# A change to a kernel

A Trainium2 kernel in raw Bass. Each change is traced through the code before it is run; then its result is given, and at the end why.

## The inputs

From the reference program:

~~~python
D_MODEL = 1024
BATCH = 1
SEQ = 512
DEPTH = 1
D_MIX = D_MODEL
D_REC = D_MIX // 2
D_ATT = D_MIX - D_REC
N_LRU_BLOCKS = 8
LRU_BLOCK = D_REC // N_LRU_BLOCKS
LRU_C = 8.0
CONV_WIDTH = 4
HEAD_DIM = 64
N_HEADS = D_ATT // HEAD_DIM
DILATED_PATTERNS = ((128, 1), (512, 4), (2048, 16))
ROPE_THETA = 10000.0
NORM_EPS = 1e-6
NEG_INF = -1e30
D_IN_PROJ = 2 * D_REC + 4 * D_ATT
SPLIT_IDX = (D_REC, 2 * D_REC, 2 * D_REC + D_ATT, 2 * D_REC + 2 * D_ATT, 2 * D_REC + 3 * D_ATT)
GRID_W = 64
CTX_LEN = 256
N_BRANCH = 3
BRANCH_WIDTH = D_MODEL // 2
POOL_WINDOWS = (2, 4, 8, 16)
POOL_GROUPS = len(POOL_WINDOWS)
POOL_GROUP_DIM = BRANCH_WIDTH // POOL_GROUPS
DIFF_HEAD_DIM = 64
DIFF_HEADS = BRANCH_WIDTH // (2 * DIFF_HEAD_DIM)
DIFF_V_DIM = 2 * DIFF_HEAD_DIM
DIFF_QK_WIDTH = DIFF_HEADS * 2 * DIFF_HEAD_DIM
DIFF_V_WIDTH = DIFF_HEADS * DIFF_V_DIM
ROPE_AXIS_FREQS = DIFF_HEAD_DIM // 4
Q_BLOCK = 128
RWKV_HEAD = 64
RWKV_HEADS = BRANCH_WIDTH // RWKV_HEAD
DECAY_LORA = 64
def setup_inputs(seed=0):
    out = dict(first_inputs(seed))
    for name, value in second_inputs(seed + 1).items():
        if name != "x":
            out[name + "_2"] = value
    return out
def setup_inputs(seed=0):
    import zlib
    import numpy as np
    out = dict(_drawn_inputs(seed))
    spreads = {}
    factors = {'conv_b': 3.531,
     'b_rg_a': 8.0,
     'b_rg_x': 8.0,
     'norm1_g_2': 4.24,
     'norm2_g_2': 3.234,
     'pool_scale_2': 3.405,
     'q_norm_g_2': 8.0,
     'k_norm_g_2': 8.0,
     'lambda_qk_2': 4.548,
     'subln_g_2': 27.596,
     'decay_w2_2': 6.55,
     'aaa_a0_2': 2.711,
     'aaa_a2_2': 3.628,
     'k_k_2': 22.417,
     'k_a_2': 3.399,
     'gn_w_2': 43.028,
     'gn_b_2': 64.0}
    for name, (base, spread) in spreads.items():
        noise = np.random.default_rng([zlib.crc32(name.encode()), seed]).standard_normal(out[name].shape)
        drawn = base * np.exp(spread * noise) if base else spread * noise
        out[name] = jnp.asarray(drawn.astype(out[name].dtype))
    for name, factor in factors.items():
        out[name] = (out[name] * factor).astype(out[name].dtype)
    return out
~~~

## The kernel

This version passes the check below. Parts that the changes do not touch are left out, as marked.

~~~python
import math
from contextlib import ExitStack
import numpy as np
import concourse.bass as bass
from concourse import mybir
F = mybir.dt.float32
I32 = mybir.dt.int32
U32 = mybir.dt.uint32
ALU = mybir.AluOpType
ACT = mybir.ActivationFunctionType
AX = mybir.AxisListType.X
D = 1024
# ... lines 13 to 61 left out
    def up(self, *name):
        self.n += 16
        self.at[name] = self.n
        return self.sem, 16
# ... lines 66 to 73 left out
    def wait_ge(self, *tokens):
        for sem, value in tokens:
            if value > self.seen.get(id(sem), 0):
                self.seen[id(sem)] = value
                self.e.wait_ge(sem, value)
# ... lines 79 to 102 left out
    def dma(self, out, in_, signal, by_element=False):
        if by_element:
            self.e.dma_start(out, in_, allow_slow_non_contiguous=True).then_inc(*signal)
        else:
            self.e.dma_start(out, in_).then_inc(*signal)
# ... lines 108 to 155 left out
    def mm(self, out, lhs, rhs, start, stop):
        return self.ends(self.e.matmul(out, lhs, rhs, start=start, stop=stop))
# ... lines 158 to 165 left out
    def take(self, ring, *name):
        i = self.turn.get(ring, 0)
        self.turn[ring] = i + 1
        banks = ring[i % len(ring)]
        banks = banks if isinstance(banks, tuple) else (banks,)
        tokens = [t for b in banks if self.who[b] is not None for t in self.freed.get(self.who[b], ())]
        for b in banks:
            self.who[b] = name
        if len(banks) == 1:
            self.place[name] = self.tile[:, banks[0], :]
        else:
            self.place[name] = self.tile[:, banks[0]:banks[-1] + 1, :].rearrange("p a b -> p (a b)")
        return tokens
# ... lines 179 to 193 left out
            self.step()
class Arena:
    def __init__(self, tile, n, top=0):
        self.t, self.n, self.top = tile, n, top
    def get(self, w, dt=None, **dims):
        a = self.t[:, self.top:self.top + w]
        self.top += w
        assert self.top <= self.n, (self.top, self.n)
        if dt is not None:
            a = a.bitcast(dt)
        if dims:
            names = " ".join(dims)
            a = a.rearrange(f"p ({names}) -> p {names}", **dims)
        return a
def bc(ap, n):
    return ap.unsqueeze(2).broadcast_to([128, ap.shape[1], n])
def bm(ap, n):
    return ap.unsqueeze(1).broadcast_to([128, n, ap.shape[1]])
ALL8 = (0, 1, 2, 3, 4, 5, 6, 7)
MBANK = ((7,), (0,))
GBANK = (5,)
BRBANK = (0, 1, 3, 4, 5, 7)
LBANK = (0, 1, 2, 3, 4, 5, 6)
ABANK = (1, 2, 3, 4)
OBANK = (5, 6)
YTBANK = (5,)
STRIO = ((0, 1, 2), (3, 4, 5))
TBANK = (6,)
YBANK = (7,)
XBANK = (2, 3, 4, 5)
FIRSTBANK = (7,)
FBANK = (0, 1)
class Stream:
    def __init__(self, bufs, counts, order):
        self.bufs, self.counts = bufs, counts
        self.slot = {c: n % len(bufs) for n, c in enumerate(order)}
        self.before = {c: order[n - len(bufs)] for n, c in enumerate(order) if n >= len(bufs)}
    def buf(self, c):
        return self.bufs[self.slot[c]]
    def count(self, c):
# ... lines 234 to 240 stand in the diff
kn1.00 u1.10 x2.00 gate p1.01 kn1.10 x2.10 gate p1.11 u2.00 gate x3.00 gate u3.00 gate x4.00 gate u2.10 u4.00 gate x5.00 gate x3.10 u5.00 gate gate
g1.01 s.000 u3.10 gate m.000 g2.01 gv.001 x4.10 a.001 x1.01 gate u4.10 kn0.01 s.001 u1.01 x5.10 kn1.01 gate u5.10 p1.02 g1.11 s.100 m.001 y.00 g2.11
x2.01 gate m.100 gv.010 x1.11 a.010 gv.101 kn0.11 a.101 u1.11 u2.01 kn1.11 gate x3.01 p1.12 u3.01 gate x4.01 gate x2.11 gate s.101 u4.01 u2.11 gate
m.101 x3.11 y.10 x5.01 gate gv.110 u5.01 a.110 u3.11 gate gate g1.02 s.010 x4.11 gate m.010 g2.02 gate gv.011 u4.11 a.011 x1.02 x5.11 kn0.02 s.011
gate u5.11 u1.02 kn1.02 g1.12 co.02 s.110 m.011 y.01 g2.12 m.110 x2.02 gate gv.111 gv.020 a.111 a.020 x1.12 kn0.12 s.111 p1.03 u1.12 m.111 y.11 gate
gv.120 u2.02 a.120 gate x3.02 gate u3.02 kn1.12 co.12 gate x2.12 x4.02 gate p1.13 u4.02 gate u2.12 x5.02 gate x3.12 u5.02 gate g1.03 s.020 u3.12 gate
m.020 gate g2.03 gate gv.021 x1.03 a.021 x4.12 kn0.03 u1.03 gate s.021 u4.12 kn1.03 co.03 x5.12 x2.03 gate u5.12 p1.04 g1.13 s.120 m.021 y.02 m.120
x1.13 gv.030 gate u2.03 a.030 u1.13 gv.121 gate a.121 x3.03 g2.13 s.121 gate m.121 y.12 kn0.13 gv.130 kn1.13 a.130 co.13 u3.03 x2.13 gate p1.14 x4.03
gate u2.13 u4.03 gate x3.13 x5.03 gate u3.13 u5.03 gate gate gate g1.04 s.030 x4.13 gate m.030 g2.04 gate u4.13 gv.031 x1.04 a.031 x5.13 kn0.04 gate
u5.13 s.031 u1.04 g1.14 s.130 kn1.04 co.04 gate m.130 x1.14 p1.05 gv.131 u1.14 a.131 m.031 y.03 g2.14 x2.04 gv.040 gate a.040 s.131 kn0.14 kn1.14
u2.04 gate co.14 m.131 x3.04 y.13 p1.15 u3.04 gv.140 gate a.140 x4.04 x2.14 gate u2.14 u4.04 gate x5.04 gate u5.04 gate gate x3.14 g1.05 u3.14 s.040
gate m.040 g2.05 gate x4.14 gv.041 u4.14 a.041 x1.05 x5.14 gate kn0.05 s.041 gate u5.14 u1.05 kn1.05 g1.15 s.140 co.05 x2.05 m.041 m.140 g2.15 y.04
gv.141 x1.15 a.141 kn0.15 gv.050 u1.15 s.141 a.050 kn1.15 gate co.15 x2.15 u2.05 m.141 x3.05 gate u2.15 y.14 x3.15 u3.05 gv.150 gate f.04 a.150 u3.15 x4.05 f.14
gate x4.15 gate gate gate u4.15 u4.05 f.04 x5.15 f.14 gate u5.15 x5.05 gate s.150 u5.05 gate s.050 m.150 gate gv.151 m.050 a.151 gate gv.051
s.151 a.051 gate s.051 m.151 y.15 end.1 m.051 gate y.05 end.0 gate gate gate
"""
VECTOR_STEPS = """
a.000 ls.00 a.100 p2.00 p3.00 ls.10 g1.00 p2.10 p3.10 g2.00 g1.10 x1.00 g2.10 u1.00 x1.10 u1.10 x2.00 x2.10 ls.01 u2.00 x3.00 p2.01 u3.00 p3.01 x4.00
ls.11 u4.00 u2.10 x5.00 p2.11 p3.11 x3.10 u5.00 g1.01 u3.10 m.000 g2.01 x4.10 x1.01 u4.10 u1.01 x5.10 u5.10 g1.11 m.001 g2.11 m.100 x1.11 x2.01 ls.02
u1.11 u2.01 x3.01 p2.02 u3.01 p3.02 x4.01 x2.11 ls.12 u4.01 u2.11 m.101 x5.01 x3.11 p2.12 p3.12 u5.01 u3.11 g1.02 m.010 x4.11 g2.02 u4.11 x5.11 x1.02
u5.11 u1.02 g1.12 m.110 m.011 g2.12 x2.02 co.02 x1.12 u1.12 m.111 ls.03 u2.02 p2.03 x3.02 p3.03 u3.02 x2.12 x4.02 co.12 u4.02 ls.13 x5.02 u2.12 x3.12
u5.02 p2.13 p3.13 g1.03 m.020 g2.03 u3.12 x1.03 x4.12 u1.03 u4.12 co.03 x5.12 x2.03 u5.12 g1.13 m.021 ls.04 x1.13 m.120 u1.13 u2.03 p2.04 p3.04 g2.13
m.121 x3.03 co.13 u3.03 x2.13 x4.03 ls.14 u2.13 u4.03 x3.13 x5.03 p2.14 p3.14 u5.03 u3.13 g1.04 x4.13 m.030 g2.04 u4.13 x5.13 x1.04 u5.13 u1.04 g1.14
co.04 m.130 x1.14 u1.14 ls.05 m.031 g2.14 x2.04 p2.05 p3.05 u2.04 co.14 m.131 x3.04 u3.04 ls.15 x4.04 x2.14 p2.15 u4.04 x5.04 p3.15 u5.04 u2.14 x3.14
g1.05 m.040 u3.14 g2.05 x4.14 u4.14 x5.14 x1.05 u5.14 u1.05 g1.15 m.140 x2.05 m.041 g2.15 y.04 x1.15 f.04 u1.15 f.04 co.05 co.15 x2.15 u2.05 m.141
x3.05 u2.15 f.04 y.14 x3.15 u3.05 f.14 x4.05 u3.15 f.14 x4.15 f.04 f.14 f.14 f.04 f.14 u4.15 x5.15 u4.05 u5.15 x5.05 u5.05 m.150 m.050 y.15 m.151
end.1 y.05 m.051 end.0
"""
SCALAR_STEPS = """
w.00 p1.00 gate p2.00 w.10 p1.10 gate p2.10 gate a.000 kn.00 kn.10 w.01 gate p1.01 p2.01 w.11 p1.11 gate a.100 p2.11 gate s.000 a.001 kn.01 s.001 w.02
p1.02 s.100 gate a.010 kn.11 p2.02 w.12 p1.12 a.101 gate s.101 p2.12 a.110 gate s.010 a.011 kn.02 s.011 s.110 gate a.111 a.020 s.111 w.03 p1.03 p2.03
kn.12 a.120 gate w.13 p1.13 p2.13 gate s.020 a.021 gate kn.03 s.021 w.04 p1.04 s.120 y.02 p2.04 a.121 a.030 s.121 gate y.12 kn.13 a.130 w.14 p1.14
p2.14 gate s.030 gate a.031 kn.04 s.130 s.031 w.05 p1.05 p2.05 a.131 gate a.040 s.131 kn.14 y.03 y.13 w.15 p1.15 p2.15 a.140 gate s.040 gate a.041
kn.05 s.041 s.140 a.141 kn.15 s.141 a.050 gate f.04 a.150 f.14 gate f.04 f.14 gate s.150 s.050 a.151 s.151 end.1 a.051 gate s.051 end.0 gate
"""
def steps(text):
    for s in text.split():
        name, at = (s.split(".") + [""])[:2]
        yield (name, *map(int, at), *[0] * (3 - len(at)))
def build(nc, T_):
# ... lines 281 to 283 left out
    mods2 = internal("mods2", (2, 6144))
    xd = internal("xd", (128, 4096))
    kd = [internal(f"kd{i}", (128, w)) for i, w in enumerate((2048, 3072, 3072))]
    gd = internal("gd", (24, 128, 512))
    brd = internal("brd", (2, 128, 2048))
    fd = internal("fd", (S, D))
    out_rows = T_["out"].rearrange("o s d -> (o s) d")
    out_d = T_["out"].rearrange("o (t p) d -> p (o t) d", p=128)
    x_in = T_["x"].rearrange("o (t p) d -> p (o t) d", p=128)
    ctx_in = T_["ctx_2"].rearrange("o (t p) d -> p (o t) d", p=128)
    fdv = fd.rearrange("(t p) d -> p t d", p=128)
    ctx = ExitStack()
    with ctx:
        A_ = ctx.enter_context(nc.sbuf_tensor("arena", [128, NCOL], F))
        PSUM = ctx.enter_context(nc.psum_tensor("psum", [128, 8, 512], F))
        def sem(n):
            return ctx.enter_context(nc.semaphore(n))
        T, V, A, G, Y = Line(sem("s_pe"), False), Line(sem("s_dve"), True), Line(sem("s_act"), True), \
            Line(sem("s_pool"), True), Line(sem("s_sp"), False)
        ps = Psum(PSUM)
        counts = []
        def dma(name):
            counts.append(Count(sem("d_" + name)))
            return counts[-1]
        d_par, d_cst, d_x, d_bias, d_lnc, d_pos, d_wbd, d_na = [
            dma(n) for n in ("par", "cst", "x", "bias", "lnc", "pos", "wbd", "na")]
        d_mod = [dma(f"mod{i}") for i in range(5)]
        d_g1, d_n1, d_n3, d_tb, d_xd, d_br, d_rw, d_gn = [
            dma(n) for n in ("g1", "n1", "n3", "tb", "xd", "br", "rw", "gn")]
        d_xb, d_re0, d_re1, d_rt, d_rc, d_out = [
            dma(n) for n in ("xb", "re0", "re1", "rt", "rc", "out")]
        d_fd = [dma("fd0"), dma("fd1")]
        d_rope, d_pw = dma("rope"), dma("pw")
        d_half = {(NP - 1, q): dma(f"half{q}") for q in (2, 3, 4, 5)}
        d_xg, d_yo = [dma("xg0"), dma("xg1")], [dma("yo0"), dma("yo1")]
        d_xgo, d_yoo = [dma("xgo0"), dma("xgo1")], [dma("yoo0"), dma("yoo1")]
        d_sp, d_kr, d_gw = [dma(f"sp{i}") for i in range(3)], [dma("kr0"), dma("kr1")], [dma(f"gw{i}") for i in range(3)]
        d_b4 = [dma("b40"), dma("b41")]
        d_gs, d_gl = dma("gs"), [dma(f"gl{i}") for i in range(8)]
        d_ah, d_ap, d_aq, d_ae = [dma("ah0"), dma("ah1")], [dma("ap0"), dma("ap1")], dma("aq"), dma("ae")
# ... lines 324 to 329 stand in the diff
        P = {n: par[:, a:b] for n, (a, b) in COLS.items()}
        ident, ones = C["ident"], C["ones"]
        mark0 = ar.top
        X, HT = ar.get(4096, t=4, d=1024), ar.get(4096, k=8, s=512)
        base = ar.top
        r0 = ar.get(4096)
        sg = r0[:, 0:24]
        bsum = ar.get(14 * 128)
        mrow = [ar.get(128) for _ in range(3)]
        small1, sq1 = ar.get(64), ar.get(1024)
        mods = small1[:, 40:56]
        ht1 = [r0[:, 1024 * i:1024 * (i + 1)] for i in range(4)]
        XA, XC = ar.get(2064, m=4, s=516), ar.get(2048, m=4, s=512)
        half_in = [r0[:, 2048 * i:2048 * i + 2048].rearrange("p (k n) -> p k n", k=4) for i in range(2)]
        sums_v = [bsum[:, 512 * i:512 * i + 512] for i in range(3)] + [sq1[:, 512 * i:512 * i + 512] for i in range(2)]
        piece_in = [A_[:, NCOL - 4096 + 1024 * i:NCOL - 3072 + 1024 * i].rearrange("p (k n) -> p k n", k=2) for i in range(2)]
        sums_p = [A_[:, NCOL - 2048 + 512 * i:NCOL - 1536 + 512 * i] for i in range(2)]
        chunk_in = A_[:, NCOL - 4096:NCOL].rearrange("p (k n) -> p k n", k=8)
        dead = Arena(A_, 0, ar.top)
        GA, QT, KT = [ar.get(2048, m=4, s=512) for _ in range(3)]
        VN, GB = [ar.get(2048, t=4, s=512) for _ in range(2)]
        tm = [ar.get(512) for _ in range(6)]
        LNC = ar.get(LNC_N)
        COS, SIN = ar.get(512), ar.get(512)
        quarter_in = [A_[:, t0:t0 + 1024].rearrange("p (k n) -> p k n", k=2) for t0 in (*[ar.top - 1024 - LNC_N - 3072 + 1024 * i for i in range(3)], ar.top - 1024)]
        dead.n = ar.top
        lws, nbb, st1, nst = ar.get(32), ar.get(512), ar.get(64), ar.get(64)
        posb, ang, rk, ru = tm[0].bitcast(I32), tm[1], tm[2], tm[3]
        lw = [lws[:, 4 * i:4 * i + 4] for i in range(8)]
        wbd, Sb3, Pb3, sqj = ar.get(1024), ar.get(512), ar.get(512), ar.get(512)
        sl = [r0[:, 512 * i:512 * (i + 1)] for i in range(8)]
        Sb, Pb, PTb, YB = [*sl[0:2], Sb3], [sl[2], sl[3], Pb3], sl[4:6], sl[6:8]
        arow = [ar.get(128) for _ in range(5)]
        YBT = XA.rearrange("p m s -> p (m s)")[:, 0:2048].rearrange("p (m s) -> p m s", m=4)
        G1, np_, gsc, shc, n1, gs1, sh1, sq2 = [dead.get(1024) for _ in range(8)]
        msb, ht2 = [dead.get(1024) for _ in range(2)], [dead.get(1024) for _ in range(2)]
        CX = dead.get(2048, t=2, d=1024)
        HCT = r0[:, 0:2048].rearrange("p (k s) -> p k s", k=8)
        ar.top = base + 2048
        small = ar.get(64)
# ... lines 370 to 405 left out
        wb = lambda c: Arena(A_, 4096 * W.slot[c] + 4096, 4096 * W.slot[c])
# ... lines 407 to 438 left out
        c4 = lambda n: slice(128 * n, 128 * n + 128)
# ... lines 440 to 445 left out
        gt = [HT[:, i, :] for i in range(8)]
        early = W.buf(42)[:, 0:2048].rearrange("p (m s) -> p m s", m=4)
# ... lines 448 to 483 left out
        rest += [ar.get(4096), HT.rearrange("p k s -> p (k s)")]
# ... lines 485 to 492 left out
        j0 = len(MAIN_CHUNKS) % 3
        ebufs = [EB0, *rest[0:2], wbufs[j0], B01.rearrange("p b m s -> p (b m s)"), EB10, wbufs[(j0 + 1) % 3], wbufs[(j0 + 2) % 3],
                 rest[2], rest[3], X.rearrange("p t d -> p (t d)")]
        def used(n):
            return [c for p in range(n + 1) for c in [(p, q) for q in range(4 if p < n else 0)] + [(p - 1, q) for q in (4, 5) if p]]
        USED = used(NP - 1) + [(NP - 1, q) for q in range(6)]
        WE = Stream(ebufs, [dma(f"we{i}") for i in range(11)], USED)
        WO = Stream(ebufs[0:6], [dma(f"wo{i}") for i in range(6)], used(NO))
        hl = lambda k: HT[:, k, :]
        hc = lambda k: HCT[:, k, :]
        wk = lambda c: W.buf(c).rearrange("p (k n) -> p k n", k=8)
        wq = lambda c: W.buf(c).rearrange("p (k n) -> p k n", k=4)
        q4 = lambda b: b.rearrange("p (q s) -> p q s", q=4)
        def load(c):
            if c in W.before:
                Y.wait_ge(T["w", W.before[c]])
            Y.dma(W.buf(c), T_["w"][c], W.count(c).up("w", c))
        def modulation_blocks(b, w, ks):
            for k in ks:
                for t in range(4):
                    T.mm(b[32 * t:32 * t + 32, 0:128], cs[:, k, :], w[:, k, c4(t)], k == 0, k == 7)
        def modulation_row(j):
            T.wait_ge(V["cs"], W.landed(j), *ps.take(ALL8, "mr", j))
            modulation_blocks(ps["mr", j], wk(j), range(8))
            T.then_inc("w", j)
        def modulation_columns(j):
            T.wait_ge(A["mr", j], d_cst["cst"], *ps.take(ALL8, "mc", j))
            T.tr(ps["mc", j][:, 0:128], mrow[j % 3], ident)
            T.then_inc("mc", j)
        def turn8(name, n, h, ring):
            for half in range(2):
                T.wait_ge(*ps.take(ring, name, n, half))
                b = ps[name, n, half]
                for q in range(4):
                    T.tr(b[:, c4(q)], h[:, c4(4 * half + q)], ident)
                T.then_inc(name, n, half)
        def turn8_act(name, n, dst, i):
            A.wait_ge(T[name, n, 0])
            A.act(dst[:, 0:4, c4(i)], q4(ps[name, n, 0]), ACT.Copy).then_inc(name, n, 0)
            ps.free(A.last(), name, n, 0)
        def turn8_dve(name, n, dst, i):
# ... lines 534 to 557 stand in the diff
                if j == 3:
                    A.wait_ge(T["mc", 0])
                A.act(mrow[j % 3], ps["mr", j][:, 0:128], ACT.Copy).then_inc("mr", j)
                ps.free(A.last(), "mr", j)
            A.wait_ge(d_par["par"])
            A.act(sg, par[:, 0:24], ACT.Sigmoid).then_inc("cs_sg")
            A.wait_ge(d_x["x"])
            for i in range(4):
                A.act(sq1, X[:, i, :], ACT.Square, accum_out=small1[:, i:i + 1])
            A.wait_ge(V["eps"])
            A.act(small1[:, 12:16], small1[:, 0:4], ACT.Sqrt, bias=eps[:, 0:1], scale=1.0 / D).then_inc("sq1")
# ... lines 569 to 579 stand in the diff
                    A.act(HT[:, k, :], HT[:, k, :], ACT.Identity, scale=mods[:, 8 + k:9 + k], bias=mods[:, k:k + 1])
                A.then_inc("ht", j)
        def pre_vector():
            def columns(j):
                o = mods[:, 4 * j:4 * j + 4]
                V.wait_ge(T["mc", j])
                V.tt(o, ps["mc", j][:, 0:128].rearrange("p (t v) -> p t v", t=4)[:, :, 0], P["b_mod"][:, 4 * j:4 * j + 4], ALU.add)
                ps.free(V.last(), "mc", j)
            V.zero(eps[:, 0:1], value=EPS)
            V.zero(eps[:, 1:2], value=GN_EPS)
            V.zero(eps[:, 2:3], value=0.0).then_inc("eps")
            V.zero(cs)
            V.zero(cs[:, 0, 16:17], value=1.0)
            V.wait_ge(A["cs_sg"], d_par["par"])
            V.tt(cs[:, :, 0:3].rearrange("p k v -> p v k"), sg.rearrange("p (v k) -> p v k", v=3),
                 par[:, 0:24].rearrange("p (v k) -> p v k", v=3), ALU.mult).then_inc("cs")
            V.wait_ge(A["sq1"])
            V.rec(small1[:, 24:28], small1[:, 12:16])
            for i in range(4):
# ... lines 599 to 608 stand in the diff
                for k in (4 * j - 8, 4 * j - 6):
                    V.ts(HT[:, k, :], HT[:, k, :], mods[:, 8 + k:9 + k], mods[:, k:k + 1], ALU.mult, ALU.add)
# ... lines 611 to 617 stand in the diff
            load(9)
            load(10)
            for n in (2, 3, 4, 5, 6):
                half_load(n)
            load(11)
            for n in range(7, 12):
                half_load(n)
            chunk_load(6)
            Y.wait_ge(V["rope1", 9, 3])
            quarters_load(14)
            load(12)
            load(13)
            chunk_load(7)
            chunk_load(8)
            quarters_load(15)
            chunk_load(9)
        def proj1_gpsimd():
            G.wait_ge(T["w", 2])
            G.dma(posb, T_["positions"][0, :].partition_broadcast(128), d_pos.up("pos"))
            G.dma(wbd, T_["w_rg"], d_wbd.up("wbd"))
# ... lines 638 to 649 stand in the diff
                        T.mm(b, HT[:, k, c4(m)], w[:, k, :], k == 0, k == 7)
# ... lines 651 to 657 stand in the diff
            for q in range(4):
                last = A.act(out[32 * q:32 * q + 32], in_[32 * (q ^ 1):32 * (q ^ 1) + 32], ACT.Copy)
            return last
        def proj1_scalar():
            for t, (c, m) in enumerate(PROJ1):
                if t == 1:
                    A.wait_ge(V["ang"])
                    A.act(COS, ru, ACT.Sin)
                    A.act(SIN, ang, ACT.Sin).then_inc("sincos")
                    A.wait_ge(V["lw1"])
                    A.act(lw[2], lw[1], ACT.Exp).then_inc("lw2")
                b = ps["p1", c, m]
                if c not in (8, 9):
                    A.wait_ge(T["p1", c, m])
                if c == 6:
                    A.act(XA[:, m, 4:516], b, ACT.Copy).then_inc("xa", m)
                    ps.free(A.last(), "p1", c, m)
                elif c == 7:
                    A.act(GA[:, m, :], b, ACT.Sigmoid).then_inc("ga", m)
                elif c in (8, 9):
                    A.wait_ge(T["p1", c, m])
                    if (c, m) > (8, 1):
                        A.wait_ge(V["rope1", c, m - 2] if m > 1 else V["rope1", 8, m + 2])
                    halves_swapped(tm[m % 2], b).then_inc("rot1", c, m)
                elif c == 10:
                    A.wait_ge(V["yan"])
                    A.act(VN[:, m, :], b, ACT.Copy).then_inc("v1", m)
                    ps.free(A.last(), "p1", c, m)
                lru_scalar(t)
        def proj1_vector():
            def rotate(c, m):
                o, turned_ = (QT if c == 8 else KT)[:, m, :], tm[m % 2]
                yield
                V.wait_ge(A["rot1", c, m])
                V.tt(o, ps["p1", c, m], COS, ALU.mult)
                ps.free(V.last(), "p1", c, m)
                V.tt(turned_, turned_, SIN, ALU.mult)
                V.tt(o, o, turned_, ALU.add).then_inc("rope1", c, m)
            V.ts(lw[0], P["lam"], -1.0, None, ALU.mult)
            V.tt(lw[1], P["lam"], lw[0], ALU.min).then_inc("lw1")
# ... lines 698 to 749 left out
        def half_load(n):
            if n > 1:
                Y.wait_ge(V["half", n - 2])
            else:
                Y.wait_ge(T["mc", 3])
            Y.dma(half_in[n % 2].rearrange("p k n -> p (k n)"), T_["w"][ada_chunk(BY_VECTOR[n // 2]), :, 2048 * (n % 2):2048 * (n % 2) + 2048],
                  d_ah[n % 2].up("half", n))
        def quarters_load(j):
            if j == 15:
                Y.wait_ge(V["half", 13])
            for q in range(4):
                Y.dma(quarter_in[q].rearrange("p k n -> p (k n)"), T_["w"][ada_chunk(j), :, 1024 * q:1024 * q + 1024], d_aq.up(j, q))
        def piece_load(n):
            if n > 1:
                G.wait_ge(V["piece", n - 2])
            G.dma(piece_in[n % 2].rearrange("p k n -> p (k n)"), T_["w"][ada_chunk(16 + n // 4), :, 1024 * (n % 4):1024 * (n % 4) + 1024],
                  d_ap[n % 2].up("piece", n))
        def chunk_load(j):
            if j > 6:
                Y.wait_ge(T["ada", j - 1])
            Y.dma(chunk_in.rearrange("p k n -> p (k n)"), T_["w"][ada_chunk(j)], d_ae.up(j))
        def ada_rows_vector(n):
            j, k = BY_VECTOR[n // 8], n % 8
            if j < 14:
                w = half_in[n // 4 % 2][:, k % 4, :]
                if k % 4 == 0:
                    V.wait_ge(d_ah[n // 4 % 2]["half", n // 4])
# ... lines 777 to 794 left out
            if k % 4 == 3:
                V.then_inc("half", n // 4)
# ... lines 797 to 802 left out
        def ada_tensor(j, ring):
            v, = ADA_VECTORS[j]
            T.wait_ge(V["half", 2 * BY_VECTOR.index(j) + 1], *ps.take(ring, "ada", j))
# ... lines 806 to 824 left out
        def lru_gpsimd():
            G.dma(nbb, T_["norm_att"].partition_broadcast(128), d_na.up("na"))
            G.dma(mods1, T_["bias1"], d_bias.up("mods1"))
            G.dma(mods2, T_["bias2"], d_bias.up("mods2"))
            for j in ADA[:12]:
                if j == 6:
                    G.wait_ge(V["yan"], *mods_stored(5))
                    G.dma(G1, mods1[2048:3072].partition_broadcast(128), d_g1.up("g1"))
                    G.dma(np_, T_["norm_post"].partition_broadcast(128), d_g1.up("np"))
# ... lines 834 to 838 left out
        def lru_tensor(t):
            m = t - 1
            if 0 <= m < 4:
                for j in range(2):
                    T.wait_ge(V["xc", m], d_wbd["wbd"], *ps.take(ALL8, "gate", m, j))
                    T.mm(ps["gate", m, j], wbd[:, c4(4 * j + m)], XC[:, m, :], True, True).then_inc("gate", m, j)
            if t == 9:
                T.wait_ge(*ps.take(ALL8, "rs"))
                for m in range(4):
                    T.wait_ge(A["rsq", m])
                    T.mm(ps["rs"], ones, squares[m], m == 0, m == 3)
                T.then_inc("rs")
# ... lines 851 to 919 left out
        def att_tensor():
# ... lines 921 to 925 left out
            def gate_rows(i, k):
                if k == 0:
                    T.wait_ge(W.landed(11), *ps.take(MBANK[i % 2], "p1", 11, i))
                T.mm(ps["p1", 11, i], HT[:, k, c4(i)], wk(11)[:, k, :], k == 0, k == 7)
# ... lines 930 to 1044 left out
        def out1_sync():
            row = lambda v, i: mods2[v, i * 1024:(i + 1) * 1024].partition_broadcast(128)
            Y.wait_ge(T["pv1", 31], V["yb", 3], V["yan"], A["yr", 3], *mods_stored(9))
            Y.dma(CX, ctx_in, d_n1.up("cx"))
            Y.dma(shc, row(1, 0), d_n1.up("shc"))
            Y.dma(gsc, row(1, 1), d_n1.up("gsc"))
            Y.dma(n1, T_["norm1_g_2"].partition_broadcast(128), d_n1.up("n1"))
            Y.dma(sh1, row(0, 0), d_n3.up("sh1"))
            Y.dma(gs1, row(0, 1), d_n3.up("gs1"))
        def out1_tensor():
            ps.turn[ALL8] = 1
            T.wait_ge(V["yan"])
            for i in range(4):
                for hf in range(2):
                    if (i, hf) == (1, 1):
                        att_gated_tensor(3)
                    T.wait_ge(W.landed(12 + hf), V["ybt", i], *ps.take(ALL8, "mix", i, hf))
                    w, b = wk(12 + hf), ps["mix", i, hf]
# ... lines 1063 to 1067 left out
                for n in TURNS.get(i, ()):
                    T.wait_ge(V["h2", n])
                    turn8("f2", n, ht2[NORMS.index(n) % 2], ALL8)
            T.wait_ge(W.landed(26), A["f2", 2, 0], V["f2", 2, 1])
            for m in range(2):
                T.wait_ge(*ps.take(ALL8, "p2", "pool", m))
                for k in range(8):
                    T.mm(ps["p2", "pool", m][:, 0:384], wk(26)[:, k, c4(m)], HT[:, k, 0:384], k == 0, k == 7)
            T.wait_ge(V["h2", 3])
            turn8("f2", 3, ht2[1], ALL8)
            T.mark("end1")
        def turned(n):
            return (HT, n) if n < 4 else (HCT, n - 4)
        def out1_scalar():
# ... lines 1082 to 1100 left out
            turn8_act("f2", 3, HT, 3)
            A.mark("end1")
        def out1_vector():
# ... lines 1104 to 1133 left out
            turn8_dve("f2", 3, HT, 3)
# ... lines 1135 to 1139 left out
        before = {b: a for a, b in zip([("start", 0)] + TILES2, TILES2)}
# ... lines 1141 to 1145 left out
        def proj2_sync():
            for c in (26, 27, 28, 29):
                load(c)
        def proj2_gpsimd():
            G.wait_ge(T["pv1", 31], V["ybt", 3], A["yr", 3])
            G.dma(TB, T_["ropes"], d_rope.up("rope"))
            G.dma(PW, T_["pool_w_2"][0].rearrange("g c d -> c g d"), d_pw.up("pw"))
            G.wait_ge(*end1())
            G.dma(lqb, T_["lambda_qk_2"][0].rearrange("a b -> (a b)").partition_broadcast(128), d_tb.up("lq"))
            G.dma(SUB, T_["subln"].partition_broadcast(128), d_tb.up("sub"))
# ... lines 1156 to 1162 left out
        def proj2_tensor():
            def pooled(m):
                yield
                T.wait_ge(V["pool", m], d_pw["pw"], *ps.take(ALL8, "pw", m))
                T.mm(ps["pw", m], PW[:, m, :], pt[(m + 1) % 2][:, 0:512], True, True).then_inc("pw", m)
            def normed(n, m):
                yield
                w = wide(n)
                T.wait_ge(A["sq", n, m], *ps.take(ALL8, "bs", n, m))
# ... lines 1172 to 1174 left out
            for n, m in TILES2:
                c = CHUNK2[n]
                begun = n == "pool" and m < 2
                if not begun:
                    T.wait_ge(W.landed(c), *ps.take(ALL8, "p2", n, m))
                w, b = wk(c), ps["p2", n, m][:, 0:wide(n)]
                for k in range(8):
                    if begun:
                        T.mm(b[:, 384:512], w[:, k, c4(m)], HT[:, k, 384:512], k == 0, k == 7)
# ... lines 1184 to 1191 left out
                if (n, m) in ADA_SUMS:
                    ada_tensor(ADA_SUMS[n, m], ALL8)
# ... lines 1194 to 1232 left out
        def proj2_vector():
# ... lines 1234 to 1270 left out
            for n, m in TILES2:
# ... lines 1272 to 1275 left out
                if before[n, m] in ADA_SUMS:
                    ada_vector(ADA_SUMS[before[n, m]])
# ... lines 1278 to 1298 left out
        def diff_tensor():
# ... lines 1300 to 1304 left out
            def entry(fi, ks):
                if ks[0] == 0:
                    T.wait_ge(W.landed(30), *ps.take(FBANK if fi else FIRSTBANK, "p3", fi))
                for k in ks:
                    T.mm(ps["p3", fi], wk(30)[:, k, c4(fi)], hl(k), k == 0, k == 7)
# ... lines 1310 to 1312 left out
            for x in range(NX + 3):
                if x < NX:
                    i, h = IT2[x]
                    T.wait_ge(*ps.take(STRIO, "s2", x))
                    for mp, at, keys in ((0, 0, slice(0, 512)), (1, 768, slice(0, 256)), (1, 1024, slice(256, 768)), (0, 512, slice(512, 768))):
                        r = slice(64 * mp, 64 * mp + 64)
# ... lines 1319 to 1439 left out
        def gate_load(i):
# ... lines 1441 to 1443 left out
            src = T_["w"][34 + 2 * n + m // 4, :, 1024 * (m % 4) + 512 * h_:1024 * (m % 4) + 512 * h_ + 512]
            Y.dma(GP3[i % 3].rearrange("p k n -> p (k n)"), src, d_gw[i % 3].up(i))
        def proj3_sync():
            for c in (30, 31, 32, 33):
                load(c)
            Y.wait_ge(*mods_stored(17))
            Y.dma(EB0, T_["w"][45], WE.count((0, 0)).up("w", (0, 0)))
# ... lines 1451 to 1453 left out
        def proj3_gpsimd():
            G.wait_ge(*end3(), *mods_stored(17))
            for dst, n in ((W2, "decay_w2"), (A2, "aaa_a2"), (G2, "gate_w2"), (MK, "masks")):
                G.dma(dst, T_[n], d_rw.up(n))
        def proj3_tensor():
            def values(fi):
                for hf in range(2):
                    T.wait_ge(V["sh", fi], *ps.take(ALL8, "vt", fi, hf))
# ... lines 1462 to 1466 left out
            def keys(m):
                for hf, (o, n) in enumerate(((0, 512), (512, 256))):
                    T.wait_ge(A["kq", m], *ps.take(ALL8, "kb", m, hf))
# ... lines 1470 to 1473 left out
            ps.turn[ALL8] = 6
            for c, m, fi in TILES3:
                T.wait_ge(W.landed(c))
                w = wk(c)
                if has_c(fi):
                    T.wait_ge(*ps.take(ALL8, "p3c", fi))
# ... lines 1480 to 1482 left out
                if fi > 2:
                    T.wait_ge(*ps.take(ALL8, "p3", fi))
# ... lines 1485 to 1589 left out
        def gate_tensor():
            for j, (n, m) in enumerate(GJ):
                T.wait_ge(*ps.take(GBANK, "gt", n, m))
                for k in range(8):
# ... lines 1594 to 1596 left out
                    T.mm(ps["gt", n, m], GP3[i % 3][:, k % 4, :], HT[:, k, :], k == 0, k == 7)
# ... lines 1598 to 1608 left out
        half = lambda a, lv: a.rearrange("p h (b two m) -> p h b two m", two=2, m=1 << lv)
        all8 = lambda a: a.rearrange("p h n -> p (h n)")
        rows = lambda i: slice(64 * i, 64 * i + 64)
        h8 = lambda a: a.rearrange("p (h n) -> p h n", h=8)
        cut = lambda i: slice(32 * i, 32 * i + 32)
# ... lines 1614 to 1679 left out
        def rec_tensor(step, d, n, h_, fin):
# ... lines 1681 to 1715 left out
            elif step[0] == "x":
# ... lines 1717 to 1719 left out
                for h in range(8):
                    if lv < 5:
                        for g in range(4):
                            T.mm(b[cut(g), 16 * h:16 * h + 16], GB[cut(g), h, cut(g % 2)],
                                 half(B.TI[cut(g), h:h + 1, :], lv)[:, 0, :, d, :], True, True)
# ... lines 1725 to 1779 left out
            elif step == "y":
                if lat(d, n):
                    T.wait_ge(*ps.take(B.ybank, "y", d, n))
                    b, kept = ps["y", d, n], [B.MP[(2 * n + B.halves[p]) % 4] for p in range(2)]
                    for m in range(4):
# ... lines 1785 to 1787 left out
                        for q in range(2):
                            h, hs = 2 * m + q, slice(128 * m + 64 * q, 128 * m + 64 * q + 64)
# ... lines 1790 to 1865 left out
        def rec_gpsimd():
# ... lines 1867 to 1888 left out
            for dst, n in ((GW, "gn_w_2"), (GBi, "gn_b_2")):
                G.dma(dst, T_[n][0, :].partition_broadcast(128).rearrange("p (m s) -> p m s", m=4), d_gn.up(n))
            for d in range(2):
                G.mark("rend", d)
        def rec_vector(step, d, n, h_, fin):
# ... lines 1894 to 1896 left out
            if step == "ls":
                L, sig, back = flat(B.L), flat(B.sig), slice(None, None, (1, -1)[d])
# ... lines 1899 to 1965 left out
            elif step[0] == "u":
# ... lines 1967 to 1969 left out
                if lv < 5:
                    o = half(B.TI, lv)[:, :, :, d, :]
# ... lines 1972 to 2007 left out
        def merge_sync():
# ... lines 2009 to 2015 left out
            for j in range(8, 24):
                Y.wait_ge(V["mg", *GJ[j - 8]])
                gate(j)
                if j == 9:
                    Y.wait_ge(T["br", 0, 7])
                    load(42)
                if j == 12:
                    load(43)
                if j == 20:
                    load(44)
        def merge_gpsimd():
            G.wait_ge(T["lu", 0, 5, 5], T["co", 0, 5], V["tu", 0, 5])
            G.dma(early.rearrange("p m s -> p (m s)"), brd[0], d_re0.up("b0"))
            for c in (40, 41):
                if c == 41:
                    G.wait_ge(*rend(0), *rend(1))
                G.wait_ge(T["w", W.before[c]])
                G.dma(W.buf(c), T_["w"][c], d_b4[c - 40].up("w"))
# ... lines 2034 to 2039 left out
            G.dma(tail[:, 0:288], T_["w_router"], d_rt.up("wr"))
            G.dma(TOK, T_["tok"], d_rt.up("tok"))
        def merge_tensor(last):
            for n, m in GJ:
                cb = 40 + n
                T.wait_ge(d_b4[n]["w"] if n < 2 else W.landed(cb), *ps.take(BRBANK, "br", n, m))
# ... lines 2046 to 2097 left out
        def route_tensor():
# ... lines 2099 to 2103 left out
            def out(i, hf, part):
                if part == 0:
                    T.wait_ge(W.landed(43 + hf), *ps.take(SIX, "ow", i, hf))
                for k in range(4 * part, 4 * part + 4):
                    T.mm(ps["ow", i, hf], MG[:, k, c4(i)], wk(43 + hf)[:, k, :], k == 0, k == 7)
# ... lines 2109 to 2112 left out
            def turned(i, half):
                T.wait_ge(V["x2", i, half], *ps.take(SIX, "f4", i, half))
                for q in range(4):
                    T.tr(ps["f4", i, half][:, c4(q)], X[:, i, c4(4 * half + q)], ident)
                T.then_inc("f4", i, half)
            def logits(i, half):
                if half == 0:
                    T.wait_ge(*ps.take(SIX, "rt", i))
                T.wait_ge(A["f4", i, half])
                for k in range(4 * half, 4 * half + 4):
                    T.mm(ps["rt", i][:, 0:36], HT[:, k, c4(i)], WG[:, k, :], k == 0, k == 7)
                if half:
# ... lines 2125 to 2133 left out
            def first(i):
                T.wait_ge(V["p0", i])
                for half in range(2):
                    if i == 0:
                        T.wait_ge(*ps.take(SIX, "tn", 0, half))
                    for q in range(4):
                        T.mm(ps["tn", 0, half][:, c4(q)], X[:, i, c4(4 * half + q)], P0[:, i, :], (i, q) == (0, 0), (i, q) == (3, 3))
                    if i == 3:
                        T.then_inc("tn", 0, half)
# ... lines 2143 to 2172 left out
        def over_slots_tensor(p):
            if p in (0, 14):
                n, w, part = (("gate", NP, in_pair), ("gate2", NO, in_over))[p == 14]
                T.wait_ge(V[n], *ps.take(ALL8, n))
# ... lines 2177 to 2180 left out
            if p == 12:
                T.wait_ge(*ps.take(ALL8, "slots2"))
# ... lines 2183 to 2187 left out
        def route_scalar():
            ss = small
            def turned(i, half):
                A.wait_ge(T["f4", i, half])
                A.act(HT[:, 4 * half:4 * half + 4, c4(i)], q4(ps["f4", i, half]), ACT.Copy).then_inc("f4", i, half)
                ps.free(A.last(), "f4", i, half)
# ... lines 2194 to 2399 left out
        def experts_sync():
            ended = (T["br0"], V["br0"], A["br0"], d_rt["tok"])
            free = [ended, ended, (T["w", MAIN_CHUNKS[-3]],), (T["w", 41],), (T["w", 42],), (T["w", MAIN_CHUNKS[-2]],), (T["w", MAIN_CHUNKS[-1]],),
                    (T["ow", 3, 1],), (T["rt", 3],), (T["f4", 3, 1], A["h3", 3], d_out["x", 3], T["tn", 0, 1])]
            def by_depth(p, q):
                for part in range(2):
                    for c in ((p, q), (p, q + 1)):
                        cols = slice(2048 * part, 2048 * part + 2048)
                        Y.dma(WE.buf(c)[:, cols], T_["w"][piece(*c)][:, cols], WE.count(c).up("w", c) if part else d_half[c].up("half"))
            for n, (p, q) in enumerate(USED):
                if n == 0:
                    continue
                if WE.before.get((p, q)) == (0, 0):
                    Y.wait_ge(T["enh"])
                    for c in USED[n:n + 2]:
                        Y.dma(WE.buf(c)[:, 0:2048], T_["w"][piece(*c)][:, 0:2048], WE.count(c).up("w0", c))
                Y.wait_ge(*(free[n - 1] if n < 11 else (T["we", WE.before[p, q]],)))
                if WE.before.get((p, q)) in ((0, 0), (0, 1)):
                    Y.dma(WE.buf((p, q))[:, 2048:4096], T_["w"][piece(p, q)][:, 2048:4096], WE.count((p, q)).up("w", (p, q)))
                elif (p, q) not in d_half:
                    Y.dma(WE.buf((p, q)), T_["w"][piece(p, q)], WE.count((p, q)).up("w", (p, q)))
                elif q % 2:
                    by_depth(p, q - 1)
        def expert_turn_tensor(T, ps, p, xg):
            T.wait_ge(xg)
            for half_ in range(2):
                T.wait_ge(*ps.take(ALL8, "tn", p, half_))
# ... lines 2427 to 2429 left out
        def expert_enter_tensor(T, V, A, ps, p, j, W_):
            w = [W_.buf((p, 2 * j + s)).rearrange("p (k n) -> p k n", k=8) for s in range(2)]
            parted = W_ is WE and (p, 2 * j) in d_half
            landed = [W_.landed((p, 2 * j + s)) for s in range(2)]
            T.wait_ge(*[d_half[p, 2 * j + s]["half"] for s in range(2)] if parted else landed, A["xt", p], V["xt", p], *ps.take(ALL8, "en", p, j))
            for k in range(8):
                if parted and k == 4:
                    T.wait_ge(*landed)
                for s in range(2):
                    r = slice(64 * s, 64 * s + 64)
# ... lines 2440 to 2445 left out
        def expert_back_tensor(T, V, ps, p):
            T.wait_ge(V["ac", p], *ps.take(ALL8, "eb", p))
# ... lines 2448 to 2450 left out
        def expert_leave_tensor(T, A, ps, p, W_):
            w = [W_.buf((p, 4 + s)).rearrange("p (k n) -> p k n", k=4) for s in range(2)]
            parted = W_ is WE and (p, 4) in d_half
            T.wait_ge(A["act", p])
            for depth in ((0, 1), (2, 3)) if parted else ((0, 1, 2, 3),):
                T.wait_ge(*[d_half[p, q]["half"] if parted and 0 in depth else W_.landed((p, q)) for q in (4, 5)])
                for hf in range(2):
                    if 0 in depth:
                        T.wait_ge(*ps.take(ALL8, "dn", p, hf))
                    for k in depth:
                        for s in range(2):
                            r = slice(64 * s, 64 * s + 64)
# ... lines 2463 to 2467 left out
        def experts_tensor(T, V, A, ps, W_, xg, n, over_slots=lambda p: None):
# ... lines 2469 to 2486 left out
        def experts_vector(T, V, A, ps, n, first, yo, over_slots=iter(()), gating=lambda: None):
# ... lines 2488 to 2497 left out
            for p in range(n + 1):
# ... lines 2499 to 2507 left out
                for u in ((), (p - 1,), (p - 1, p))[(p > 0) + (n == NP and p == n - 2)] if (n, p) != (NP, n - 1) else ():
# ... lines 2509 to 2515 left out
                    for hf in range(2):
                        V.wait_ge(T["dn", u, hf])
                        cols = slice(512 * hf, 512 * hf + 512)
# ... lines 2519 to 2522 left out
        def experts_scalar(T, V, A, ps, n, gating=lambda: None):
# ... lines 2524 to 2554 left out
        def over_load(r, p, q):
            if (p, q) in WO.before:
                Y.wait_ge(oT["we", WO.before[p, q]])
            src = T_["w"][0] if Y.dry else T_["w"][bass.ds(r * 3 + (45 + q // 2), 1)][0]
            Y.dma(WO.buf((p, q)), src, WO.count((p, q)).up("w", (p, q)))
# ... lines 2560 to 2817 left out
def mask_constants():
# ... lines 2819 to 2823 left out
    for d in range(2):
# ... lines 2825 to 2831 left out
        before = (t < s) if d == 0 else (t > s)
        c["si%d" % d] = np.concatenate([before, before | (t == s)], 1)
# ... lines 2834 to 2886 left out
~~~

## The check

Each version is built for the chip and then run in the instruction-level simulator with its race detector on. The run must end, and the outputs must be finite and agree with the reference within bounds. A version can fail by a data race, a semaphore race, a deadlock, NaN or inf, wrong values, a read of memory that it has not written, or a refusal by the build. The simulator fills memory that was never written with NaN and refuses most reads of bytes that still belong to an earlier tile.

## Change 1, to the kernel above

~~~diff
--- before.py
+++ after.py
@@ -234,7 +234,7 @@
         return self.counts[self.slot[c]]
     def landed(self, c):
         return self.count(c)["w", c]
-MAIN_CHUNKS = [0, 1, 2, 3, 6, 7, 8, 9, 10, 11, 12, 13, *range(26, 34), *range(40, 45)]
+MAIN_CHUNKS = [0, 2, 6, 1, 3, None, 7, 8, 9, 10, 11, 12, 13, *range(26, 34), *range(40, 45)]
 FIRST_GATES = 3
 TENSOR_STEPS = """
 p1.00 p1.10 gate gate gate gate gate g1.00 gate g2.00 gate gate gate g1.10 gv.000 x1.00 a.000 kn0.00 g2.10 gate gate gv.100 u1.00 a.100 x1.10 kn0.10
@@ -324,6 +324,8 @@
         ar = Arena(A_, NCOL - 4096)
         wbufs = [ar.get(4096) for _ in range(3)]
         W = Stream(wbufs, [dma(f"w{i}") for i in range(3)], MAIN_CHUNKS)
+        W.before[9] = 6
+        d_w6 = dma("w6")
         cst, par, eps = ar.get(NCONST), ar.get(NPARAM), ar.get(4)
         cs, lamc, iov, iovn = ar.get(256, k=8, v=32), ar.get(1), ar.get(16, I32), ar.get(1, I32)
         C = {n: cst[:, a:b] for n, (a, b) in CONSTS.items()}
@@ -534,24 +536,27 @@
             V.wait_ge(T[name, n, 1])
             V.cp(dst[:, 4:8, c4(i)], q4(ps[name, n, 1])).then_inc(name, n, 1)
             ps.free(V.last(), name, n, 1)
+        def half_of_6(i):
+            o = slice(2048 * i, 2048 * i + 2048)
+            Y.dma(W.buf(6)[:, o], T_["w"][6, :, o], W.count(6).up("w", 6) if i else d_w6.up("half"))
         def pre_sync():
             Y.dma(par, T_["params"], d_par.up("par"))
             Y.dma(cst, T_["consts"], d_cst.up("cst"))
             Y.dma(X, x_in, d_x.up("x"))
-            for c in range(4):
-                load(c)
+            load(0)
+            load(2)
+            half_of_6(0)
+            load(1)
+            load(3)
+            half_of_6(1)
         def pre_tensor():
             modulation_row(0)
             for i in range(4):
                 T.wait_ge(V["n1", i])
                 turn8("f1", i, ht1[i], ALL8)
-            modulation_row(1)
+            modulation_row(2)
             modulation_columns(0)
-            modulation_row(2)
-            modulation_columns(1)
             modulation_columns(2)
-            modulation_row(3)
-            modulation_columns(3)
         def pre_scalar():
             def row(j):
                 A.wait_ge(T["w", j])
@@ -569,11 +574,11 @@
             row(0)
             for i in range(4):
                 turn8_act("f1", i, HT, i)
-            row(1)
             row(2)
             A.wait_ge(V["f1", 3, 1])
             for j in (2, 3):
                 if j == 3:
+                    row(1)
                     row(3)
                 A.wait_ge(V["gmod", j])
                 for k in (4 * j - 7, 4 * j - 5):
@@ -599,10 +604,9 @@
                 V.ts(ht1[i], X[:, i, :], small1[:, 24 + i:25 + i], None, ALU.mult).then_inc("n1", i)
             for i in range(4):
                 turn8_dve("f1", i, HT, i)
-            columns(0)
-            columns(1)
             V.wait_ge(A["f1", 3, 0])
             for j in (2, 3):
+                columns(j - 2)
                 columns(j)
                 o = mods[:, 4 * j:4 * j + 4]
                 V.stt(o, o, 1.0, P["npre"][:, 4 * j - 8:4 * j - 4], ALU.add, ALU.mult).then_inc("gmod", j)
@@ -611,7 +615,7 @@
                 V.then_inc("ht", j)
         PROJ1 = [(c, m) for c in (6, 7, 8, 9, 10) for m in range(4)]
         def proj1_sync():
-            for c in (6, 7, 8):
+            for c in (7, 8):
                 load(c)
             half_load(0)
             half_load(1)
@@ -638,12 +642,22 @@
             G.wait_ge(A["ht", 3])
             G.dma(LNC, T_["lnc"], d_lnc.up("lnc"))
         def proj1_tensor():
+            T.wait_ge(A["ht", 2], V["ht", 2], d_w6["half"])
+            for m in range(4):
+                T.wait_ge(*ps.take(ALL8, "p1", 6, m))
+                for k in range(4):
+                    T.mm(ps["p1", 6, m], wk(6)[:, k, c4(m)], HT[:, k, :], k == 0, False)
+                if m < 2:
+                    modulation_row((1, 3)[m])
+                if m > 0 and m < 3:
+                    modulation_columns((1, 3)[m - 1])
+            T.wait_ge(A["ht", 3], V["ht", 3])
             for t, (c, m) in enumerate(PROJ1):
-                T.wait_ge(W.landed(c), *ps.take(ALL8, "p1", c, m))
+                T.wait_ge(W.landed(c))
+                if c > 6:
+                    T.wait_ge(*ps.take(ALL8, "p1", c, m))
                 w, b = wk(c), ps["p1", c, m]
-                for k in range(8):
-                    if t == 0 and k % 4 == 0:
-                        T.wait_ge(A["ht", 2 + k // 4], V["ht", 2 + k // 4])
+                for k in range(4 if c == 6 else 0, 8):
                     if c < 10:
                         T.mm(b, w[:, k, c4(m)], HT[:, k, :], k == 0, k == 7)
                     else:
@@ -651,7 +665,7 @@
                 T.then_inc("p1", c, m)
                 if m == 3:
                     T.mark("w", c)
-                lru_tensor(t)
+                lru_tensor(t - 1 if t < 6 else t)
                 if ("p1", t) in ADA_SUMS:
                     ada_tensor(ADA_SUMS["p1", t], ALL8)
         def halves_swapped(out, in_):
~~~

### Trace

1. The hunks in order.
   - `MAIN_CHUNKS` becomes 0, 2, 6, 1, 3, None, 7, 8, ..., which moves the slots of `W`.
   - `W.before[9] = 6`, plus a new DMA semaphore `d_w6`.
   - `half_of_6` loads chunk 6 in two halves, and `pre_sync` is reordered around it.
   - `pre_tensor` does rows 0 and 2 and columns 0 and 2 only.
   - `pre_scalar` moves `row(1)` into j == 3.
   - `pre_vector` calls `columns(j - 2)` inside the loop.
   - `proj1_sync` drops the load of 6.
   - `proj1_tensor` runs k 0..3 of the four chunk 6 groups early, with rows and columns 1 and 3 between them.
   - `lru_tensor` is shifted by one trip for t < 6.

2. Slots. By index mod 3: 0→0, 2→1, 6→2, 1→0, 3→1, None→2, 7→0, 8→1, 9→2, 10→0, 11→1, 12→2. The predecessors are 1←0, 3←2, 7←1, 8←3, 10←7, 11←8, 12←9. Chunk 9 would get None, for which no `T["w", None]` exists, but the override gives 6, the real last user of slot 2. From 10 on every predecessor is as before, because all indices moved by exactly one.

3. End of the stream. The length goes from 25 to 26, so `j0` goes from 1 to 2. Chunk 42 is now index 23, slot 2, which is `wbufs[j0]`; 43 is slot 0 and 44 is slot 1, the next two in `ebufs`. The `free` list uses `MAIN_CHUNKS[-3]`, 41, 42, [-2] and [-1], by name. `early` and `wb(c)` go through `W`. Any fixed slot in left-out lines cannot be judged.

4. Does a semaphore mix two loads? Slot 0 counts 16 (chunk 0), 32 (1), 48 (7), and `load(1)` waits on `T["w", 0]`, which follows T's wait for 16. Slot 1 is alike for 2, 3 and 8. On slot 2's semaphore only the second half of 6 gives 16, and 9 gives 32 after `T["w", 6]`. The first half has `d_w6` to itself. The Trainium skill warns that two DMAs in flight on one semaphore can fill each other's count; the halves are on separate ones, so that does not arise.

5. Bytes of the halves. `wk(6)` is k=8 by n=512, so columns 0:2048 are k 0..3 and 2048:4096 are k 4..7. T reads k 0..3 after `d_w6["half"]`, and k 4..7 after `W.landed(6)`. Both halves are covered before their first read.

6. Could the opening order deadlock? Y: 0, 2, half 0, `load(1)` on `T["w",0]`, `load(3)` on `T["w",2]`, half 1, 7 on `T["w",1]`, 8 on `T["w",3]`, then `half_load(0)` on `T["mc",3]`. T: row 0, turns, row 2, mc0 (needs A's mr0), mc2 (mr2), then `ht 2` of both. A: row 0, turns, row 2, then `gmod 2`, which V gives after mc0 and mc2. After `ht 2`, A does `row(1)`; T has passed the same point and issues row 1 once chunk 1 lands, whose load needed only row 0. Row 3 and columns 1 and 3 follow likewise. No cycle.

7. Data used by the modulation. For j=2, HT k 0..3 needs mods 0:4 and 8:12, written by `columns(0)` and `columns(2)`. For j=3, k 4..7 needs 4:8 and 12:16, from columns 1 and 3. V's write of 4:8 may run while A still reads mods 1, 3, 9, 11: different bytes. `gmod 3` covers A's later reads. `mrow[0]` is reused by row 3 after `T["mc",0]`; rows 1 and 2 have their own buffers.

8. Is HT read early? T waits for both `ht 2` before k 0..3; A and V then write only k 4..7. `A["ht",3]` and `V["ht",3]` stand before the t loop. Closed.

9. Banks on `ALL8`, in order of taking: mr0 0; f1 1..7, 0; mr2 1; mc0 2; mc2 3; p1(6,0) 4; mr1 5; p1(6,1) 6; mr3 7; mc1 0; p1(6,2) 1; mc3 2; p1(6,3) 3. Each wait is for a holder freed already or by work that T has made possible: p1(6,2) needs A's mr2, mc3 needs V's `columns(0)`, p1(6,3) needs `columns(2)`. The four open groups are in banks 4, 6, 1, 3, and the interleaved rows and transposes in 5, 7, 0, 2. The skill says that a `first_mm` clears written bits over its bank, so a shared bank would spoil the sums; none is shared. The continuation starts at k=4 with start false and accumulates.

10. Trips with gates. `lru_tensor` gets -1, 0, 1, 2, 3, 4 for t 0..5, then 6 and up. Gates need arguments 1..4, met at t=2..5; argument 5 is skipped and the printed part does nothing with it. At t=2 gate(0,*) takes banks 4 and 5, held by p1(6,0), freed by A's `xa 0`, and mr1. At t=3: banks 6 and 7, p1(6,1) and mr3. At t=4: p1(7,0) takes 0 (mc1), gate(2,*) takes 1 (p1(6,2)) and 2 (mc3). At t=5: p1(7,1) takes 3 (p1(6,3)), gate(3,*) takes 4 and 5, held by gate(0,*). Every p1(6,m) was finished before its bank is taken again.

11. Can A block on a gate that T now issues a trip later? If `lru_scalar(1)` waits for gate 0, T reaches it at t=2 with `xc 0`, the `d_wbd` load, A's first copy and mr1 behind it. If `lru_scalar(2)` waits for gate 1, T needs p1(6,1), freed at A's t=1. For gate 2: p1(6,2), freed at t=2 before the `lru` call. For gate 3: p1(6,3), freed at t=3. None waits forward.

12. Later reuse. Taking resumes with p1(7,2) in 6 (gate 1,0), p1(7,3) in 7, and p1(8,0) in 0, held by p1(7,0). Before, p1(7,0)'s bank was wanted at t=9 by `rs`; now at t=8. Its release lies in left-out vector lines, after `ga 0` from A's t=4. p1(7,1) is wanted at t=10, formerly t=11. Nothing printed puts these releases behind chunk 8's results. The count of takings agrees again after t=5 (30 in both), so later banks match the old pattern.

13. Other moved waits. G's `T["w", 2]` now precedes rows 1 and 3, but `tm[0]` and `wbd` are separate from the buffers in use. `half_in` overlays `ht1` and `sg`; `T["mc",3]` is after the turns and after `V["cs"]`. One more semaphore fits, as far as the printed list counts.

14. Weighing. The riskiest new access is the accumulation of chunk 6 over interleaved matmuls, closed by distinct banks and by the waits on `ht 3` and `W.landed(6)`. What remains is the unseen vector order behind the t=8 bank, and unseen fixed slots. A pass is the forecast.

Verdict before the run: it passes the check (chance of passing: 86 in 100).

### Result

The version passed the check. It also gave the right result on a Trainium2 chip.

## Why change 1 passed

A near version failed with a semaphore race:

~~~text
SemaphoreRace: PE (I-165) waits for semaphore $175 d_w2 >= 16, which can be met by SP (I-16840) (incremented it to 16) and also by SP (I-16845) (incremented it to 32): on hardware the wait may pass after either.
~~~

From that version to this one:

~~~diff
--- before.py
+++ after.py
@@ -234,5 +234,5 @@
         return self.counts[self.slot[c]]
     def landed(self, c):
-        return self.count(6 if c == "6a" else c)["w", c]
+        return self.count(c)["w", c]
 MAIN_CHUNKS = [0, 2, 6, 1, 3, None, 7, 8, 9, 10, 11, 12, 13, *range(26, 34), *range(40, 45)]
 FIRST_GATES = 3
@@ -326,4 +326,5 @@
         W = Stream(wbufs, [dma(f"w{i}") for i in range(3)], MAIN_CHUNKS)
         W.before[9] = 6
+        d_w6 = dma("w6")
         cst, par, eps = ar.get(NCONST), ar.get(NPARAM), ar.get(4)
         cs, lamc, iov, iovn = ar.get(256, k=8, v=32), ar.get(1), ar.get(16, I32), ar.get(1, I32)
@@ -538,5 +539,5 @@
         def half_of_6(i):
             o = slice(2048 * i, 2048 * i + 2048)
-            Y.dma(W.buf(6)[:, o], T_["w"][6, :, o], W.count(6).up("w", 6 if i else "6a"))
+            Y.dma(W.buf(6)[:, o], T_["w"][6, :, o], W.count(6).up("w", 6) if i else d_w6.up("half"))
         def pre_sync():
             Y.dma(par, T_["params"], d_par.up("par"))
@@ -642,5 +643,5 @@
             G.dma(LNC, T_["lnc"], d_lnc.up("lnc"))
         def proj1_tensor():
-            T.wait_ge(A["ht", 2], V["ht", 2], W.landed("6a"))
+            T.wait_ge(A["ht", 2], V["ht", 2], d_w6["half"])
             for m in range(4):
                 T.wait_ge(*ps.take(ALL8, "p1", 6, m))
~~~

The easiest place to break was loading chunk 6 in two halves, with `load(1)` and `load(3)` between them but nothing that makes the second wait for the first to land. In the passing version the first half counts on its own semaphore: `W.count(6).up("w", 6) if i else d_w6.up("half")`. The tensor queue waits for `d_w6["half"]` before k 0..3, and for `W.landed(6)`, which is 16 on `d_w2`, before k 4..7. Chunk 9 raises `d_w2` to 32 only after `T["w", 6]`.

The near version put both halves on `d_w2`, as "6a" (16) and 6 (32), and waited for `W.landed("6a")`. The message names that wait, `d_w2 >= 16`, and the two SP increments, to 16 and to 32. That these are the two halves is read from the lines that differ.

The deciding rule is in the message: a wait must not be one that either of two increments can meet, unless the one it does not count is ordered after the wait or after the increments it counted. The DMA skill page gives the hardware reason: engines finish independently, so the later transfer's increments can fill the earlier one's count.

The early sums stay intact as well: the open chunk 6 groups lie in banks 4, 6, 1 and 3, while the rows and transposes between them use 5, 7, 0 and 2.

The trace in hindsight. The forecast was right. Step 4 decided it: the halves are "on separate ones", and `d_w2` gets 16 from the second half and 32 from chunk 9 only after `T["w", 6]`. Steps 2, 3, 7, 9 and 10 recount correctly, as do the takings of step 12: length 26, `j0` 2, the banks, and 30 takings in both. Steps 3, 11 and 12 rested partly on left-out lines: fixed slots, `lru_scalar`, and the vector release behind the bank wanted at t=8. The pass settles those doubts for the simulator, and the correct chip result shows no harm in the chip run.

To carry over. When one DMA load is split into two that are in flight together and awaited separately, check that each half has its own semaphore, and that the next load on either semaphore is ordered after the wait for the last, or after the last has landed.
